# A change to a kernel

A Trainium2 kernel in Tile for eight cores. Each change is traced through the code before it is run; then its result is given, and at the end why.

## The inputs

From the reference program:

~~~python
D_MODEL = 2048
BATCH = 1
SEQ = 512
DEPTH = 1
MEM_LEN = 256
HEAD_DIM = 128
N_CONV_GROUPS = 4
CONV_W = N_CONV_GROUPS * HEAD_DIM
CONV_K = 31
N_FOX_HEADS = 8
FOX_W = N_FOX_HEADS * HEAD_DIM
N_MEM_HEADS = 4
MEM_W = N_MEM_HEADS * HEAD_DIM
MIX_W = CONV_W + FOX_W + MEM_W
Q_BLOCK = 128
EPS = 1e-6
FORGET_BIAS_INIT = 2.0
SPLITS = (
    CONV_W,
    2 * CONV_W,
    3 * CONV_W,
    3 * CONV_W + FOX_W,
    3 * CONV_W + 2 * FOX_W,
    3 * CONV_W + 3 * FOX_W,
    3 * CONV_W + 3 * FOX_W + N_FOX_HEADS,
    3 * CONV_W + 4 * FOX_W + N_FOX_HEADS,
    3 * CONV_W + 4 * FOX_W + N_FOX_HEADS + MEM_W,
)
D_IN = 3 * CONV_W + 4 * FOX_W + N_FOX_HEADS + 2 * MEM_W
kernel_name = "hybrid_conformer_fox_memory_layer"
_drawn_inputs = setup_float32
def setup_float32(seed: int = 0) -> dict:
    key = jax.random.key(0)
    ks = jax.random.split(key, 16)
    n = jax.random.normal
    f32 = jnp.float32
    return {
        "x": n(ks[0], (BATCH, SEQ, D_MODEL), f32),
        "mem": n(ks[1], (BATCH, MEM_LEN, D_MODEL), f32),
        "norm_g": 1.0 + 0.05 * n(ks[2], (DEPTH, D_MODEL), f32),
        "mem_norm_g": 1.0 + 0.05 * n(ks[3], (DEPTH, D_MODEL), f32),
        "w_in": n(ks[4], (DEPTH, D_MODEL, D_IN), f32) * D_MODEL ** -0.5,
        "b_f": FORGET_BIAS_INIT + 0.1 * n(ks[5], (DEPTH, N_FOX_HEADS), f32),
        "conv_w": n(ks[6], (DEPTH, CONV_K, CONV_W), f32) * CONV_K ** -0.5,
        "conv_b": 0.02 * n(ks[7], (DEPTH, CONV_W), f32),
        "conv_ln_g": 1.0 + 0.05 * n(ks[8], (DEPTH, CONV_W), f32),
        "conv_ln_b": 0.02 * n(ks[9], (DEPTH, CONV_W), f32),
        "w_conv_pw": n(ks[10], (DEPTH, CONV_W, CONV_W), f32) * CONV_W ** -0.5,
        "w_mem_kv": n(ks[11], (DEPTH, D_MODEL, 2 * MEM_W), f32) * D_MODEL ** -0.5,
        "w_out": n(ks[12], (DEPTH, MIX_W, D_MODEL), f32) * MIX_W ** -0.5,
        "final_g": 1.0 + 0.05 * n(ks[13], (D_MODEL,), f32),
    }
def setup_float32(seed=0):
    import zlib
    import numpy as np
    out = dict(_drawn_inputs(seed))
    spreads = {}
    factors = {'norm_g': 2.746,
     'mem_norm_g': 8.0,
     'b_f': 52.72,
     'conv_b': 7.977,
     'conv_ln_g': 5.575,
     'conv_ln_b': 36.416}
    for name, (base, spread) in spreads.items():
        noise = np.random.default_rng([zlib.crc32(name.encode()), seed]).standard_normal(out[name].shape)
        drawn = base * np.exp(spread * noise) if base else spread * noise
        out[name] = __import__('jax').numpy.asarray(drawn.astype(out[name].dtype))
    for name, factor in factors.items():
        out[name] = (out[name] * factor).astype(out[name].dtype)
    return out
def setup_inputs():
    return {k: jnp.asarray(v).astype(jnp.bfloat16) for k, v in setup_float32(0).items()}
~~~

## The kernel

This version passes the check below.

~~~python
from concourse import mybir
import concourse.bass as bass
from concourse.libnrt import PhysicalAddress, get_dma_mask_from_physical, logical_to_physical_core_id
BF = mybir.dt.bfloat16
F32 = mybir.dt.float32
I32 = mybir.dt.int32
ALU = mybir.AluOpType
ACTF = mybir.ActivationFunctionType
AX = mybir.AxisListType
ET = mybir.EngineType
EPS = 1e-6
AXES = ("core_a", "core_b", "hbm")
GROUPS = [list(range(8))]
D = 2048
FAR = 1e30
QSCALE = 128.0 ** -0.5
def input_shard_spec():
    return {
        "x": (None, None, AXES),
        "mem": (None, None, AXES),
        "norm_g": (None, AXES),
        "mem_norm_g": (None, AXES),
        "conv_w": (None, None, AXES),
        "conv_b": (None, AXES),
        "w_mem_kv": (None, None, AXES),
        "w_out": (None, None, AXES),
        "final_g": (AXES,),
    }
def kernel(tc, ins, outs):
    nc = tc.nc
    out = outs[0]
    V, A, P, T, SP = nc.vector, nc.scalar, nc.gpsimd, nc.tensor, nc.sync
    SYNC = mybir.DependencyInfo(mybir.DependencyClass.Sync, mybir.DependencyReason.DATA)
    with (
        tc.sbuf_pool(name="sb", bufs=1) as sb,
        tc.sbuf_pool(name="wk", bufs=2) as wk,
        tc.psum_pool(name="pp", bufs=2) as pp,
        tc.psum_pool(name="pm", bufs=4) as pm,
        tc.psum_pool(name="pz", bufs=1) as pz,
        tc.manual_schedule(engines={ET.PE, ET.DVE, ET.Activation, ET.Pool}),
    ):
        def st(shape, dt, name):
            return sb.tile(shape, dt, name=name, tag=name)
        def pmt(shape, dt, name):
            return pm.tile(shape, dt, name=name, tag="pm")
        xT = [st([128, 8, 512], BF, f"xT{i}") for i in range(2)]
        s_all = st([128, 8, 4], F32, "s_all")
        s_mem = st([128, 8, 2], F32, "s_mem")
        memT = [st([128, 8, 256], BF, f"memT{i}") for i in range(2)]
        u_all = st([128, 4, 64], BF, "u_all")
        cg_all = st([128, 4, 64], BF, "cg_all")
        f_all = st([128, 8, 2], BF, "f_all")
        kv_all = st([128, 8, 256], BF, "kv_all")
        mq_all = st([128, 8, 64], BF, "mq_all")
        yf_all = [st([128, 8, 128], BF, f"yf_all{i}") for i in range(4)]
        yc_all = st([128, 4, 8, 64], BF, "yc_all")
        ym_all = st([128, 4, 8, 64], BF, "ym_all")
        z_all = [st([128, 8, 256], BF, f"z_all{b}") for b in range(4)]
        zq = [st([128, 8, 4], BF, f"zq{b}") for b in range(4)]
        shared = [*xT, *xT, s_all, f_all, s_mem, *memT, u_all, cg_all, kv_all, mq_all, *yf_all, yc_all, ym_all, *z_all, *zq]
        xr = st([128, 4, 256], BF, "xr")
        gg = st([128, 4], BF, "gg")
        for i in range(2):
            SP.dma_start(out=xr[:, 2 * i:2 * i + 2, :], in_=ins["x"][0, i * 256:(i + 1) * 256, :].rearrange("(b p) c -> p b c", p=128))
            if i == 0:
                SP.dma_start(out=gg[:, 0:2], in_=ins["norm_g"][0, :].rearrange("(k p) -> p k", p=128))
        mr = st([128, 2, 256], BF, "mr")
        pida = A.partition_id()
        pid = SP.partition_id()
        w_in = ins["w_in"]
        late, late2, late3, late4 = [], [], [], []
        def wslice(dst, col, n):
            return SP.dma_start(out=dst, in_=w_in[0, :, bass.ds(col, n)].rearrange("(j p) c -> p j c", p=128))
        def whalf(eng, dst, col, n, kk):
            return eng.dma_start(out=dst[:, kk::2, :], in_=w_in[0, :, bass.ds(col, n)].rearrange("(r k p) c -> k p r c", k=2, p=128)[kk])
        def wt(n, name):
            return st([128, 16, n], BF, name)
        w_ab, w_q, w_k, w_v = wt(128, "w_ab"), wt(128, "w_q"), wt(128, "w_k"), wt(130, "w_v")
        w_cg, w_kv, w_mq, w_fg = wt(64, "w_cg"), wt(128, "w_kv"), wt(128, "w_mq"), wt(128, "w_fg")
        w_o = wt(256, "w_o")
        w_pw = st([128, 4, 512], BF, "w_pw")
        cw = st([128, 64], BF, "cw")
        gf = st([128, 256], BF, "gf")
        bf_t = st([128, 1], BF, "bf_t")
        cb_t = st([64, 1], BF, "cb_t")
        lng = st([128, 8], BF, "lng")
        V.memset(cw[:], 0.0)
        fc = st([128, 2, 8], BF, "fc")
        whalf(A, w_ab[:, :, 0:64], pida * 64, 64, 0)
        whalf(A, w_ab[:, :, 64:128], pida * 64 + 512, 64, 0)
        first = [whalf(SP, w_q[:], pid * 128 + 1536, 128, 0)]
        first.append(SP.dma_start(out=fc[:], in_=w_in[0, bass.ds(pid * 256, 256), 4608:4616].rearrange("(k p) c -> p k c", p=128)))
        second = [whalf(SP, w_k[:], pid * 128 + 2560, 128, 0),
                  whalf(SP, w_v[:, :, 0:128], pid * 128 + 3584, 128, 0)]
        third = [whalf(SP, w_ab[:, :, 0:64], pid * 64, 64, 1),
                 whalf(SP, w_ab[:, :, 64:128], pid * 64 + 512, 64, 1),
                 SP.dma_start(out=cw[0:31, :], in_=ins["conv_w"][0, :, :]),
                 whalf(SP, w_q[:], pid * 128 + 1536, 128, 1)]
        late.append(whalf(SP, w_k[:], pid * 128 + 2560, 128, 1))
        late.append(SP.dma_start(out=gg[:, 2:4], in_=ins["mem_norm_g"][0, :].rearrange("(k p) -> p k", p=128)))
        late.append(SP.dma_start(out=mr[:], in_=ins["mem"][0, :, :].rearrange("(b p) c -> p b c", p=128)))
        late.append(whalf(SP, w_v[:, :, 0:128], pid * 128 + 3584, 128, 1))
        late.append(SP.dma_start(out=cb_t[:], in_=ins["conv_b"][0, :].rearrange("(c o) -> c o", o=1)))
        late.append(wslice(w_cg[:], pid * 64 + 1024, 64))
        late.append(SP.dma_start(out=bf_t[:], in_=ins["b_f"][0:1, bass.ds(pid, 1)].to_broadcast([128, 1])))
        late.append(SP.dma_start(out=lng[:, 0:4], in_=ins["conv_ln_g"][0, :].rearrange("(p c) -> p c", c=4)))
        late.append(SP.dma_start(out=lng[:, 4:8], in_=ins["conv_ln_b"][0, :].rearrange("(p c) -> p c", c=4)))
        for kk, group in enumerate((late, late2)):
            group.append(SP.dma_start(out=w_kv[:, kk::2, :], in_=ins["w_mem_kv"][0, :, :].rearrange("(r k p) c -> k p r c", k=2, p=128)[kk]))
        late2.append(whalf(SP, w_mq[:], pid * 128 + 5640, 128, 0))
        late2.append(whalf(SP, w_mq[:], pid * 128 + 5640, 128, 1))
        late2.append(whalf(SP, w_fg[:], pid * 128 + 4616, 128, 0))
        late2.append(whalf(SP, w_fg[:], pid * 128 + 4616, 128, 1))
        late3.append(SP.dma_start(out=w_pw[:], in_=ins["w_conv_pw"][0, :, :].rearrange("(p c) o -> p c o", c=4)))
        late4.append(SP.dma_start(out=w_o[:, 0:4, :], in_=ins["w_out"][0, 0:512, :].rearrange("(p r) c -> p r c", r=4)))
        for i in range(4, 16, 4):
            late4.append(SP.dma_start(out=w_o[:, i:i + 4, :], in_=ins["w_out"][0, i * 128:i * 128 + 512, :].rearrange("(j p) c -> p j c", p=128)))
        late4.append(SP.dma_start(out=gf[:], in_=ins["final_g"][:].rearrange("(o c) -> o c", o=1).to_broadcast([128, 256])))
        def after(group, ev, why):
            for i in group:
                tc.add_manual_dep(i.ins, ev.ins.name, SYNC, reason=why)
        ident = st([128, 128], BF, "ident")
        P.memset(ident[:], 0.0)
        P.affine_select(out=ident[:], in_=ident[:], pattern=[[-1, 128]], compare_op=ALU.not_equal,
                        fill=1.0, base=0, channel_multiplier=1)
        cmask = st([128, 128], BF, "cmask")
        P.memset(cmask[:], 0.0)
        P.affine_select(out=cmask[:], in_=cmask[:], pattern=[[-1, 128]], compare_op=ALU.is_ge,
                        fill=FAR, base=0, channel_multiplier=1)
        onesf = st([128, 128], F32, "onesf")
        V.memset(onesf[:], 1.0)
        ones_m = st([128, 128], BF, "ones_m")
        V.memset(ones_m[:], 1.0)
        U4 = [st([128, 544], BF, f"U4{g}") for g in range(2)]
        V.memset(U4[0][:], 0.0)
        warm = st([128, 1], F32, "warm")
        A.activation(warm[:], onesf[:, 0:1], ACTF.Sqrt)
        gT = st([128, 4], F32, "gT")
        V.tensor_copy(gT[:, 0:2], gg[:, 0:2])
        with tc.collective(replica_groups=GROUPS, shared_outs=[t[:] for t in shared], sems=len(shared) - 5) as cc:
            sems = list(cc.sems)
            def together(*sends):
                sem = sems.pop(0)
                inc = sum(cc.remote_dma_broadcast_einops(dst, src, remote_sem=sem, **kw) for dst, src, kw in sends)
                cc.wait_inc(sem, inc, acquire=[dst for dst, _, _ in sends])
            def bcast(dst, src, **kw):
                together((dst, src, kw))
            ALL = dict(repeat="R p f -> S p R f")
            BLK = dict(repeat="R p c f -> S p c R f")
            ROWS = dict(rearrange="R (a b) (S f) -> S (R a) b f", sizes={"a": 16, "b": 4, "f": 64})
            ssq = st([128, 6], F32, "ssq")
            sqj = st([128, 256], BF, "sqj")
            xg = [st([128, 512], BF, f"xg{kk}") for kk in range(2)]
            ps_t = {(kk, h): pmt([128, 2, 128], BF, f"ps_t{kk}{h}") for kk in range(2) for h in range(2)}
            xev = []
            def xput(kk, h):
                xev.append(V.tensor_scalar(xg[kk][:, h * 256:(h + 1) * 256], ps_t[kk, h][:].rearrange("p b f -> p (b f)"),
                                gT[:, kk:kk + 1], None, ALU.mult))
                more = [(s_all[:].bitcast(I32), ssq[:, 0:4].bitcast(I32), ALL)] if (kk, h) == (0, 1) else []
                together(*more, (xT[kk][:, :, h * 256:(h + 1) * 256], xg[kk][:, h * 256:(h + 1) * 256], ALL))
            def xtr(kk, h):
                for b in (2 * h, 2 * h + 1):
                    T.transpose(ps_t[kk, h][:, b - 2 * h, :], xr[:, b, kk * 128:(kk + 1) * 128], ident[:])
            ps_wm = pz.tile([128, 512], F32, name="ps_wm", tag="pz1")
            def pe_warm(n):
                for i in range(n):
                    T.matmul(ps_wm[:], lhsT=ones_m[:], rhs=U4[0][:, 0:512], start=True, stop=True)
            pe_warm(3)
            pidt = T.partition_id()
            below = "a core index is below 8, so its quarter is 0 or 1"
            half, flip = [nc.s_assert_within(v >> 2, 0, 1, skip_runtime_bounds_check_because=below) for v in (pidt, 7 - pidt)]
            xtr(0, 0)
            xtr(0, 1)
            pe_warm(7)
            for b in range(2):
                A.activation(sqj[:], xr[:, b, :], ACTF.Square, accum_out=ssq[:, b:b + 1])
            xput(0, 0)
            after(first, xev[-1], "x goes first")
            sqk = st([128, 256], BF, "sqk")
            for b in range(2, 4):
                V.tensor_tensor_reduce(out=sqk[:], in0=xr[:, b, :], in1=xr[:, b, :], scale=1.0, scalar=0.0,
                                       op0=ALU.mult, op1=ALU.add, accum_out=ssq[:, b:b + 1])
            V.memset(U4[1][:], 0.0)
            xput(0, 1)
            after(second, xev[-1], "x goes first")
            ones32 = st([1, 512], F32, "ones32")
            V.memset(ones32[:], 1.0)
            id32 = st([128, 128], F32, "id32")
            V.tensor_copy(id32[:], ident[:])
            e4 = st([128, 32], BF, "e4")
            for t in range(4):
                V.tensor_copy(e4[32 * t:32 * t + 32, :], ident[32 * t:32 * t + 32, 32 * t:32 * t + 32])
            def mm(ps, w, src, lo, hi):
                for i in range(lo, hi):
                    kk, r = i // 8, i % 8
                    T.matmul(ps, lhsT=w[:, 2 * r + kk, :], rhs=src[kk][:, r, :], start=(i == 0), stop=(i == 15))
            def proj(w, name, lo=0, hi=16, ps=None):
                if ps is None:
                    ps = pp.tile([128, 512], F32, name=name, tag="pp")
                mm(ps[:], w, xT, lo, hi)
                return ps
            ps_ab = [pz.tile([128, 256], F32, name=f"ps_ab{h}", tag=f"pz{h}") for h in range(2)]
            def abmm(kk, h):
                for r in range(8):
                    T.matmul(ps_ab[h][:], lhsT=w_ab[:, 2 * r + kk, :], rhs=xT[kk][:, r, h * 256:(h + 1) * 256],
                             start=(kk == 0 and r == 0), stop=(kk == 1 and r == 7))
            ps_q = [pp.tile([128, 256], F32, name=f"ps_q{h}", tag="pp") for h in range(2)]
            def qmm(kk, h):
                for r in range(8):
                    T.matmul(ps_q[h][:], lhsT=w_q[:, 2 * r + kk, :], rhs=xT[kk][:, r, h * 256:(h + 1) * 256],
                             start=(kk == 0 and r == 0), stop=(kk == 1 and r == 7))
            ps_v = [pmt([128, 2, 129], F32, f"ps_v{hb}") for hb in range(2)]
            ps_R = pmt([128, 512], F32, "ps_R")
            ps_k = pmt([128, 512], F32, "ps_k")
            def vproj(b, kk):
                for r in range(8):
                    T.matmul(ps_v[b // 2][:, b % 2, :], lhsT=xT[kk][:, r, b * 128:(b + 1) * 128],
                             rhs=w_v[:, 2 * r + kk, 0:129], start=False, stop=(kk == 1 and b % 2 == 1 and r == 7))
            abmm(0, 0)
            xtr(1, 0)
            xtr(1, 1)
            for ps in ps_v:
                T.matmul(ps[:].rearrange("p b f -> p (b f)"), lhsT=ones_m[:], rhs=U4[0][:, 0:258], start=True, stop=False)
            qmm(0, 0)
            abmm(0, 1)
            qmm(0, 1)
            fs = st([128, 8, 2], BF, "fs")
            A.activation(fs[:], fc[:].rearrange("p k c -> p c k"), ACTF.Copy)
            bcast(f_all[:].rearrange("p r k -> p (r k)").bitcast(I32).rearrange("p (r f) -> p r f", r=8), fs[:].rearrange("p c k -> p (c k)").bitcast(I32),
                  rearrange="R p (S f) -> S p R f", sizes={"f": 1})
            A.activation(w_v[:, :, 128], f_all[:].rearrange("p r k -> p (r k)"), ACTF.Copy)
            xput(1, 0)
            after(third, xev[-1], "x goes first")
            rc = st([128, 4], F32, "rc")
            V.reduce_sum(rc[:, 0:4], s_all[:].rearrange("p r f -> p f r"), axis=AX.X)
            V.tensor_scalar(rc[:, 0:4], rc[:, 0:4], 1.0 / D, EPS, ALU.mult, ALU.add)
            A.activation(rc[:, 0:4], rc[:, 0:4], ACTF.Sqrt)
            A.activation(warm[:], onesf[:, 0:1], ACTF.Tanh)
            V.reciprocal(rc[:, 0:4], rc[:, 0:4])
            dg = st([128, 2, 4, 128], BF, "dg")
            rcb = st([128, 4], BF, "rcb")
            rcl = st([128, 4], F32, "rcl")
            V.tensor_copy(rcb[:], rc[:])
            V.tensor_tensor(out=rcl[:], in0=rc[:], in1=rcb[:], op=ALU.subtract)
            for i, part in enumerate((rcb, rcl)):
                V.tensor_tensor(out=dg[:, i], in0=ident[:].unsqueeze(1).to_broadcast([128, 4, 128]),
                                in1=part[:].unsqueeze(2).to_broadcast([128, 4, 128]), op=ALU.mult)
            rch = st([128, 4], F32, "rch")
            V.tensor_scalar(rch[:], rc[:], 0.5, None, ALU.mult)
            xput(1, 1)
            after(late, xev[-1], "x goes first")
            for b in range(4):
                P.memset(z_all[b][:, 1:8, :].bitcast(I32), 0)
                P.memset(zq[b][:, 1:8, :].bitcast(I32), 0)
            cbc = st([128, 512], F32, "cbc")
            P.partition_broadcast(cbc[:, 0:8], onesf[0:1, 0:8])
            proj(w_k, "ps_k", 0, 8, ps_k)
            for b in range(4):
                vproj(b, 0)
            for i in range(2):
                T.matmul(ps_R[:], lhsT=ones_m[:], rhs=dg[:, i].rearrange("p b f -> p (b f)"), start=(i == 0), stop=(i == 1))
            R = st([128, 512], F32, "R")
            A.activation(R[:], ps_R[:], ACTF.Copy)
            idkv = st([128, 384], BF, "idkv")
            V.tensor_copy(idkv[:, 0:128], ident[:])
            cw4 = st([128, 2, 4, 32], BF, "cw4")
            V.tensor_copy(cw4[:], cw[:].rearrange("k (g c) -> k g c", g=2).unsqueeze(2).to_broadcast([128, 2, 4, 32]))
            abmm(1, 0)
            qmm(1, 0)
            abmm(1, 1)
            ps_cw = pz.tile([128, 2, 32], F32, name="ps_cw", tag="pz0")
            for g in range(2):
                T.matmul(ps_cw[:, g, :], lhsT=cw4[:, g, :, :].rearrange("k t c -> k (t c)"), rhs=ident[:, 0:32], start=True, stop=True)
            qmm(1, 1)
            ab = wk.tile([128, 512], F32, name="ab", tag="g")
            th = wk.tile([64, 512], F32, name="th", tag="t")
            u = st([64, 512], BF, "u")
            def gate_a(h):
                sl = slice(h * 256, (h + 1) * 256)
                V.tensor_tensor(out=ab[64:128, sl], in0=ps_ab[h][64:128, :], in1=R[64:128, sl], op=ALU.mult)
                A.activation(th[:, sl], ab[64:128, sl], ACTF.Tanh, scale=0.5)
                V.tensor_tensor(out=ab[0:64, sl], in0=ps_ab[h][0:64, :], in1=R[0:64, sl], op=ALU.mult)
            def gate_b(h):
                sl = slice(h * 256, (h + 1) * 256)
                V.scalar_tensor_tensor(out=u[:, sl], in0=th[:, sl], scalar=1.0, in1=ab[0:64, sl], op0=ALU.add, op1=ALU.mult)
                for g in range(2):
                    for t in range(4):
                        dst, src = U4[g][32 * t:32 * t + 32, h * 256 + 30 - t:h * 256 + 286 - t], u[32 * g:32 * g + 32, sl]
                        if 4 * g + t < 5:
                            V.tensor_copy(dst, src)
                        else:
                            A.activation(dst, src, ACTF.Copy)
            gate_a(0)
            gate_b(0)
            gate_a(1)
            cwT = st([128, 2, 8], F32, "cwT")
            for t in range(4):
                V.tensor_copy(cwT[32 * t:32 * t + 32, :, :], ps_cw[32 * t:32 * t + 32, :, t::4])
            taps = st([128, 16, 32], BF, "taps")
            V.tensor_tensor(out=taps[:], in0=e4[:].unsqueeze(1).to_broadcast([128, 16, 32]),
                            in1=cwT[:].rearrange("p g j -> p (g j)").unsqueeze(2).to_broadcast([128, 16, 32]), op=ALU.mult)
            gate_b(1)
            ps_mt = pz.tile([128, 2, 256], BF, name="ps_mt", tag="pz1")
            proj(w_k, "ps_k", 8, 16, ps_k)
            for kk in range(2):
                for b in range(2):
                    T.transpose(ps_mt[:, kk, b * 128:(b + 1) * 128], mr[:, b, kk * 128:(kk + 1) * 128], ident[:])
            V.tensor_copy(gT[:, 2:4], gg[:, 2:4])
            mg = [st([128, 256], BF, f"mg{kk}") for kk in range(2)]
            for kk in range(2):
                V.tensor_scalar(mg[kk][:], ps_mt[:, kk, :], gT[:, 2 + kk:3 + kk], None, ALU.mult)
            for b in range(2):
                A.activation(sqj[:], mr[:, b, :], ACTF.Square, accum_out=ssq[:, 4 + b:5 + b])
            ps_c = pz.tile([128, 256], F32, name="ps_c", tag="pz0")
            for jj in range(8):
                for h in range(2):
                    for g in range(2):
                        T.matmul(ps_c[h * 64 + g * 32:h * 64 + g * 32 + 32, :], lhsT=taps[:, g * 8 + jj, :],
                                 rhs=U4[g][:, 4 * jj + h * 256:4 * jj + h * 256 + 256], start=(jj == 0), stop=(jj == 7))
            cb32 = st([64, 1], F32, "cb32")
            V.tensor_copy(cb32[:], cb_t[:])
            u_c = st([64, 512], BF, "u_c")
            for h in range(2):
                ev = V.tensor_scalar(u_c[:, h * 256:(h + 1) * 256], ps_c[h * 64:(h + 1) * 64, :], 0.5, cb32[:, 0:1], ALU.mult, ALU.add)
            msem = sems.pop(0)
            whole = dict(remote_sem=msem, repeat="R p f -> S p R f")
            inc = cc.remote_dma_broadcast_einops(s_mem[:].bitcast(I32), ssq[:, 4:6].bitcast(I32), **whole)
            inc += cc.remote_dma_broadcast_einops(memT[0][:], mg[0][:], **whole)
            bcast(u_all[:], u_c[:], **ROWS)
            inc += cc.remote_dma_broadcast_einops(memT[1][:], mg[1][:], **whole)
            cc.wait_inc(msem, inc, acquire=[s_mem[:], memT[0][:], memT[1][:]])
            after(late2, ev, "u goes first")
            qT = st([128, 512], BF, "qT")
            for h in range(2):
                sl = slice(h * 256, (h + 1) * 256)
                V.scalar_tensor_tensor(out=qT[:, sl], in0=ps_q[h][:], scalar=-QSCALE, in1=R[:, sl], op0=ALU.mult, op1=ALU.mult)
            kT = st([128, 512], BF, "kT")
            V.tensor_tensor(out=kT[:], in0=ps_k[:], in1=R[:], op=ALU.mult)
            v_sb = st([128, 4, 128], BF, "v_sb")
            fz = st([128, 4], F32, "fz")
            bf32 = st([128, 1], F32, "bf32")
            V.tensor_copy(bf32[:], bf_t[:])
            ln32 = st([128, 8], F32, "ln32")
            V.tensor_copy(ln32[:], lng[:])
            vproj(0, 1)
            vproj(1, 1)
            for b in range(2):
                A.activation(v_sb[:, b, :], ps_v[0][:, b, 0:128], ACTF.Copy, scale=rch[:, b:b + 1])
            V.tensor_tensor(out=fz[:, 0:2], in0=ps_v[0][:, :, 128], in1=rc[:, 0:2], op=ALU.mult)
            vproj(2, 1)
            vproj(3, 1)
            ps_m = pmt([128, 128], F32, "ps_m")
            for c in range(4):
                T.matmul(ps_m[:, 0:64], lhsT=ones_m[:], rhs=u_all[:, c, :], start=(c == 0), stop=(c == 3))
            ud = st([128, 4, 64], F32, "ud")
            mu = st([128, 64], F32, "mu")
            usq = st([128, 4, 64], BF, "usq")
            V.tensor_tensor(out=fz[:, 2:4], in0=ps_v[1][:, :, 128], in1=rc[:, 2:4], op=ALU.mult)
            V.tensor_scalar(fz[:], fz[:], bf32[:, 0:1], None, ALU.add)
            na = st([128, 4], F32, "na")
            V.scalar_tensor_tensor(out=na[:], in0=fz[:], scalar=-1.0, in1=fz[:], op0=ALU.mult, op1=ALU.min)
            V.tensor_scalar(mu[:], ps_m[:, 0:64], -1.0 / 512, None, ALU.mult)
            V.tensor_tensor(out=ud[:], in0=u_all[:], in1=mu[:].unsqueeze(1).to_broadcast([128, 4, 64]), op=ALU.add)
            V.tensor_tensor(out=usq[:], in0=ud[:], in1=ud[:], op=ALU.mult)
            rm = st([128, 2], F32, "rm")
            V.reduce_sum(rm[:], s_mem[:].rearrange("p r f -> p f r"), axis=AX.X)
            V.tensor_scalar(rm[:], rm[:], 1.0 / D, EPS, ALU.mult, ALU.add)
            ee = st([128, 4], F32, "ee")
            A.activation(ee[:], na[:], ACTF.Exp)
            ln = st([128, 4], F32, "ln")
            A.activation(ln[:], ee[:], ACTF.Ln, bias=1.0)
            A.activation(rm[:], rm[:], ACTF.Ln)
            for b in range(2, 4):
                A.activation(v_sb[:, b, :], ps_v[1][:, b - 2, 0:128], ACTF.Copy, scale=rch[:, b:b + 1])
            lf = st([128, 4], F32, "lf")
            V.scalar_tensor_tensor(out=lf[:], in0=fz[:], scalar=0.0, in1=ln[:], op0=ALU.min, op1=ALU.subtract)
            ps_cg = pp.tile([128, 256], F32, name="ps_cg", tag="pp")
            for i in range(16):
                kk, r = i // 8, i % 8
                for h in range(2):
                    T.matmul(ps_cg[h * 64:(h + 1) * 64, :], lhsT=w_cg[:, 2 * r + kk, :], rhs=xT[kk][:, r, h * 256:(h + 1) * 256],
                             start=(i == 0), stop=(i == 15))
            for c in range(4):
                T.matmul(ps_m[:, 64:128], lhsT=ones_m[:], rhs=usq[:, c, :], start=(c == 0), stop=(c == 3))
            rv = st([128, 64], F32, "rv")
            V.tensor_scalar(rv[:], ps_m[:, 64:128], 1.0 / 512, EPS, ALU.mult, ALU.add)
            A.activation(rv[:], rv[:], ACTF.Ln)
            A.activation(rm[:], rm[:], ACTF.Exp, scale=-0.5)
            A.activation(rv[:], rv[:], ACTF.Exp, scale=-0.5)
            cg = st([64, 512], BF, "cg")
            for h in range(2):
                V.tensor_tensor(out=cg[:, h * 256:(h + 1) * 256], in0=ps_cg[h * 64:(h + 1) * 64, :],
                                in1=R[h * 64:(h + 1) * 64, h * 256:(h + 1) * 256], op=ALU.mult)
            csem = sems.pop(0)
            inc = cc.remote_dma_broadcast_einops(cg_all[:], cg[:], remote_sem=csem, **ROWS)
            PT = st([128, 4, 512], BF, "PT")
            nm = st([128, 4], F32, "nm")
            rl = st([128, 4], F32, "rl")
            pes = [None] * 4
            pss = [None] * 4
            def scores(qb):
                n = (qb + 1) * 128
                ps_s = pmt([128, 512], F32, f"ps_s{qb}")
                T.matmul(ps_s[:, 0:n], lhsT=qT[:, qb * 128:n], rhs=kT[:, 0:n], start=True, stop=False)
                T.matmul(ps_s[:, qb * 128:n], lhsT=ident[:], rhs=cmask[:], start=False, stop=True)
                pss[qb] = ps_s
            def soft(qb):
                n = (qb + 1) * 128
                ps_s = pss[qb]
                s_sb = wk.tile([128, 512], F32, name="s_sb", tag="s_sb", bufs=4)
                V.tensor_tensor_reduce(out=s_sb[:, 0:n], in0=cbc[:, 0:n], in1=ps_s[:, 0:n], scale=1.0, scalar=3.0e38,
                                       op0=ALU.add, op1=ALU.min, accum_out=nm[:, qb:qb + 1])
                pe = wk.tile([128, 512], BF, name="pe", tag="pe", bufs=4)
                A.activation(pe[:, 0:n], s_sb[:, 0:n], ACTF.Exp, scale=-1.0, bias=nm[:, qb:qb + 1], accum_out=rl[:, qb:qb + 1])
                pes[qb] = pe
            def normp(qb):
                n = (qb + 1) * 128
                if qb % 2 == 0:
                    V.reciprocal(rl[:, qb:qb + 2], rl[:, qb:qb + 2])
                if qb < 2:
                    V.tensor_scalar(pes[qb][:, 0:n], pes[qb][:, 0:n], rl[:, qb:qb + 1], None, ALU.mult)
                else:
                    A.activation(pes[qb][:, 0:n], pes[qb][:, 0:n], ACTF.Copy, scale=rl[:, qb:qb + 1])
            pps = [None] * 4
            def probsT(qb):
                ps_p = pmt([128, 4, 128], BF, f"ps_p{qb}")
                for kb in range(qb + 1):
                    T.transpose(ps_p[:, kb, :], pes[qb][:, kb * 128:(kb + 1) * 128], ident[:])
                pps[qb] = ps_p
            def putP(qb):
                V.tensor_copy(PT[:, 0:qb + 1, qb * 128:(qb + 1) * 128], pps[qb][:, 0:qb + 1, :])
            def rgate(src, name):
                t = st([128, 4, 64], F32, "t" + name)
                A.activation(t[:], src, ACTF.Tanh, scale=0.5)
                s_ = st([128, 4, 64], F32, "s" + name)
                V.scalar_tensor_tensor(out=s_[:], in0=t[:], scalar=1.0, in1=src, op0=ALU.add, op1=ALU.mult)
                return s_
            ps_kv = pp.tile([128, 256], F32, name="ps_kv", tag="pp")
            mm(ps_kv[:], w_kv, memT, 0, 2)
            ps_f = pmt([1, 512], F32, "ps_f")
            for b in range(4):
                T.transpose(ps_f[:, b * 128:(b + 1) * 128], lf[:, b:b + 1], id32[:])
            mm(ps_kv[:], w_kv, memT, 2, 16)
            crow = st([1, 512], F32, "crow")
            V.tensor_tensor_scan(out=crow[:], data0=ones32[:], data1=ps_f[:], initial=0.0, op0=ALU.mult, op1=ALU.add)
            P.partition_broadcast(cbc[:], crow[:])
            dgm = st([128, 2, 2, 128], BF, "dgm")
            rhi = st([128, 2], BF, "rhi")
            V.tensor_copy(rhi[:], rm[:])
            V.tensor_tensor(out=rm[:], in0=rm[:], in1=rhi[:], op=ALU.subtract)
            V.tensor_tensor(out=dgm[:, 0], in0=ident[:].unsqueeze(1).to_broadcast([128, 2, 128]),
                            in1=rhi[:].unsqueeze(2).to_broadcast([128, 2, 128]), op=ALU.mult)
            V.tensor_tensor(out=dgm[:, 1], in0=ident[:].unsqueeze(1).to_broadcast([128, 2, 128]),
                            in1=rm[:].unsqueeze(2).to_broadcast([128, 2, 128]), op=ALU.mult)
            scores(0)
            scores(1)
            ps_mq = proj(w_mq, "ps_mq", 0, 2)
            ps_Rm = pmt([128, 256], F32, "ps_Rm")
            for i in range(2):
                T.matmul(ps_Rm[:], lhsT=ones_m[:], rhs=dgm[:, i].rearrange("p b f -> p (b f)"), start=(i == 0), stop=(i == 1))
            Rm = st([128, 256], F32, "Rm")
            A.activation(Rm[:], ps_Rm[:], ACTF.Copy)
            soft(0)
            soft(1)
            V.tensor_tensor(out=idkv[:, 128:384], in0=ps_kv[:], in1=Rm[:], op=ALU.mult)
            proj(w_mq, "ps_mq", 2, 7, ps_mq)
            kv = st([128, 256], BF, "kv")
            ps_kt = pmt([128, 2, 128], F32, "ps_kt")
            for mb in range(2):
                T.matmul(ps_kt[:, mb, :], lhsT=idkv[:, bass.ds(half * (128 * (mb + 1)), 128)],
                         rhs=idkv[:, bass.ds(flip * (128 * (mb + 1)), 128)], start=True, stop=True)
            ev = A.activation(kv[:], ps_kt[:].rearrange("p b f -> p (b f)"), ACTF.Copy)
            inc += cc.remote_dma_broadcast_einops(kv_all[:], kv[:], remote_sem=csem, **ALL)
            cc.wait_inc(csem, inc, acquire=[cg_all[:], kv_all[:]])
            after(late3, ev, "keys go first")
            V.tensor_tensor(out=ud[:], in0=ud[:], in1=rv[:].unsqueeze(1).to_broadcast([128, 4, 64]), op=ALU.mult)
            V.tensor_tensor(out=ud[:], in0=ud[:], in1=ln32[:, 0:4].unsqueeze(2).to_broadcast([128, 4, 64]), op=ALU.mult)
            V.tensor_tensor(out=ud[:], in0=ud[:], in1=ln32[:, 4:8].unsqueeze(2).to_broadcast([128, 4, 64]), op=ALU.add)
            ut = st([128, 4, 64], F32, "ut")
            A.activation(ut[:], ud[:], ACTF.Tanh, scale=0.5)
            us = st([128, 4, 64], BF, "us")
            V.scalar_tensor_tensor(out=us[:], in0=ut[:], scalar=1.0, in1=ud[:], op0=ALU.add, op1=ALU.mult)
            normp(0)
            normp(1)
            proj(w_mq, "ps_mq", 7, 16, ps_mq)
            mq = st([128, 512], BF, "mq")
            ev = V.tensor_tensor(out=mq[:], in0=ps_mq[:], in1=R[:], op=ALU.mult)
            after(late4, ev, "queries go first")
            bcast(mq_all[:], mq[:], rearrange="R p (S f) -> S p R f", sizes={"f": 64})
            scores(2)
            scores(3)
            tgc = st([128, 4, 64], F32, "tgc")
            A.activation(tgc[:], cg_all[:], ACTF.Tanh, scale=0.5)
            soft(2)
            soft(3)
            sgc = st([128, 4, 64], F32, "sgc")
            V.scalar_tensor_tensor(out=sgc[:], in0=tgc[:], scalar=1.0, in1=cg_all[:], op0=ALU.add, op1=ALU.mult)
            normp(2)
            normp(3)
            ps_w = pz.tile([128, 4, 64], F32, name="ps_w", tag="pz1")
            def pconv():
                for co in range(4):
                    for ci in range(4):
                        T.matmul(ps_w[:, co, :], lhsT=w_pw[:, ci, co::4], rhs=us[:, ci, :], start=(ci == 0), stop=(ci == 3))
            def yconv():
                y_c = st([128, 4, 64], BF, "y_c")
                V.scalar_tensor_tensor(out=y_c[:], in0=ps_w[:], scalar=0.25, in1=sgc[:], op0=ALU.mult, op1=ALU.mult)
                bcast(yc_all[:], y_c[:], repeat="R p c f -> S p c R f")
            ps_fg = [pp.tile([128, 256], F32, name=f"ps_fg{h}", tag="pp") for h in range(2)]
            fg = wk.tile([128, 512], F32, name="fg", tag="g")
            ft = wk.tile([128, 512], F32, name="ft", tag="t")
            fo = st([128, 512], F32, "fo")
            y_f = st([128, 512], BF, "y_f")
            def fgmm(h, lo, hi):
                for i in range(lo, hi):
                    kk, r = i // 8, i % 8
                    T.matmul(ps_fg[h][:], lhsT=w_fg[:, 2 * r + kk, :], rhs=xT[kk][:, r, h * 256:(h + 1) * 256],
                             start=(i == 0), stop=(i == 15))
            def fgate(h):
                sl = slice(h * 256, (h + 1) * 256)
                V.tensor_tensor(out=fg[:, sl], in0=ps_fg[h][:], in1=R[:, sl], op=ALU.mult)
                A.activation(ft[:, sl], fg[:, sl], ACTF.Tanh, scale=0.5)
            fgmm(0, 0, 14)
            nm2 = st([128, 2], F32, "nm2")
            rl2 = st([128, 2], F32, "rl2")
            pe2 = st([128, 2, 256], BF, "pe2")
            PTm = st([128, 2, 2, 128], BF, "PTm")
            ps_ms = pmt([128, 2, 256], F32, "ps_ms")
            for h in range(4):
                t = h % 2
                T.matmul(ps_ms[t * 64:(t + 1) * 64, h // 2, :], lhsT=mq_all[:, h, :], rhs=kv_all[:, h, :], start=True, stop=True)
            V.reduce_max(nm2[:], ps_ms[:], axis=AX.X)
            V.tensor_scalar(nm2[:], nm2[:], -QSCALE, None, ALU.mult)
            for i in range(2):
                A.activation(pe2[:, i, :], ps_ms[:, i, :], ACTF.Exp, scale=QSCALE, bias=nm2[:, i:i + 1], accum_out=rl2[:, i:i + 1])
            fgmm(0, 14, 16)
            probsT(0)
            probsT(1)
            putP(0)
            putP(1)
            pconv()
            fgate(0)
            yconv()
            V.reciprocal(rl2[:], rl2[:])
            for i in range(2):
                V.tensor_scalar(pe2[:, i, :], pe2[:, i, :], rl2[:, i:i + 1], 0.5, ALU.mult, ALU.mult)
            fgmm(1, 0, 6)
            probsT(2)
            probsT(3)
            ps_o = [pp.tile([128, 256], F32, name="ps_o0", tag="pp"), pmt([128, 256], F32, "ps_o1")]
            def values(qb):
                for kb in range(qb + 1):
                    T.matmul(ps_o[qb // 2][:, (qb % 2) * 128:(qb % 2) * 128 + 128], lhsT=v_sb[:, kb, :],
                             rhs=PT[:, kb, qb * 128:(qb + 1) * 128], start=(kb == 0), stop=(kb == qb))
            def fox_o(h):
                sl = slice(h * 256, (h + 1) * 256)
                V.tensor_tensor(out=fo[:, sl], in0=fg[:, sl], in1=ps_o[h][:], op=ALU.mult)
            def fox_y(qb):
                sl = slice(qb * 128, (qb + 1) * 128)
                V.scalar_tensor_tensor(out=y_f[:, sl], in0=ft[:, sl], scalar=1.0, in1=fo[:, sl], op0=ALU.add, op1=ALU.mult)
                return yf_all[qb][:], y_f[:, sl], ALL
            values(0)
            values(1)
            fgmm(1, 6, 8)
            ps_mp = pmt([128, 2, 2, 128], BF, "ps_mp")
            for i in range(2):
                for mb in range(2):
                    T.transpose(ps_mp[:, mb, i, :], pe2[:, i, mb * 128:(mb + 1) * 128], ident[:])
            A.activation(PTm[:], ps_mp[:], ACTF.Copy)
            fox_o(0)
            together(fox_y(0))
            yf1 = fox_y(1)
            inc = cc.remote_dma_broadcast_einops(yf1[0], yf1[1], remote_sem=sems[0], **ALL)
            putP(2)
            putP(3)
            fgmm(1, 8, 13)
            def split(pool, tags, b):
                return [(pool.tile([128, hi - lo], F32, name=f"ps_z{b}{lo}", tag=t), lo, hi) for t, lo, hi in zip(tags, (0, 192), (192, 256))]
            ps_z = [split(pz, ("pz0", "pz1"), 0)]
            def zres(b):
                for part in ps_z[b]:
                    T.matmul(part[0][:], lhsT=ident[:], rhs=xr[:, b, part[1]:part[2]], start=True, stop=False)
            zres(0)
            ps_om = pmt([128, 4, 64], F32, "ps_om")
            for h in range(4):
                for mb in range(2):
                    T.matmul(ps_om[:, h, :], lhsT=kv_all[:, 4 + h, mb * 128:(mb + 1) * 128],
                             rhs=PTm[:, mb, h // 2, (h % 2) * 64:(h % 2) * 64 + 64], start=(mb == 0), stop=(mb == 1))
            sgm = rgate(mq_all[:, 4:8, :], "gm")
            y_m = st([128, 4, 64], BF, "y_m")
            V.tensor_tensor(out=y_m[:], in0=ps_om[:], in1=sgm[:], op=ALU.mult)
            inc += cc.remote_dma_broadcast_einops(ym_all[:], y_m[:], remote_sem=sems[0], **BLK)
            cc.wait_inc(sems.pop(0), inc, acquire=[yf1[0], ym_all[:]])
            fgmm(1, 13, 16)
            values(2)
            values(3)
            fgate(1)
            fox_o(1)
            together(fox_y(2), fox_y(3))
            A.activation(warm[:], onesf[:, 0:1], ACTF.Sqrt)
            ps_z.append(split(pp, ("pp", "pp"), 1))
            ps_z.append(split(pm, ("pm", "pm"), 2))
            ps_z.append(split(pm, ("pm", "pm"), 3))
            def zrow(b, part, src, base, last=False):
                ps, lo, hi = part
                for c in range(4):
                    T.matmul(ps[:], lhsT=src[:, c, 2 * b:2 * b + 2, :].rearrange("p r f -> p (r f)"),
                             rhs=w_o[:, base + c, lo:hi], start=False, stop=(last and c == 3))
            def zconv(b):
                if b:
                    zres(b)
                for part in ps_z[b]:
                    zrow(b, part, yc_all, 0)
            def zfox(b, part):
                ps, lo, hi = part
                for r in range(8):
                    T.matmul(ps[:], lhsT=yf_all[b][:, r, :], rhs=w_o[:, 4 + r, lo:hi], start=False, stop=False)
            def zsquare(b, i):
                ps, lo, hi = ps_z[b][i]
                zj = wk.tile([128, 256], BF, name="zj", tag="zj")
                A.activation(zj[:, lo:hi], ps[:], ACTF.Square, accum_out=zq[b][:, 0, 2 * i:2 * i + 2].bitcast(F32))
            def zgain(b, i):
                ps, lo, hi = ps_z[b][i]
                V.tensor_tensor(out=z_all[b][:, 0, lo:hi], in0=ps[:], in1=gf[:, lo:hi], op=ALU.mult)
            zsem = [[sems.pop(0) for _ in range(2)] for _ in range(4)]
            zloc = sems.pop(0)
            epst = st([128, 1], F32, "epst")
            V.memset(epst[:], EPS)
            def zmm(b):
                if b == 0:
                    for part in ps_z[b]:
                        zfox(b, part)
                    zconv(1)
                    zconv(2)
                for i, part in enumerate(ps_z[b]):
                    if b:
                        zfox(b, part)
                    zrow(b, part, ym_all, 12, last=True)
            def zsend(b):
                for arm in tc.SwitchCoreId([ET.Pool], n=256):
                    rank = arm.logical % 8
                    base = arm.logical - rank
                    phys = [logical_to_physical_core_id(base + r, arm.node_id_4 & 1, trn_type="TRN2") for r in range(8)]
                    masks = [get_dma_mask_from_physical(p, phys[0]) for p in phys]
                    to = PhysicalAddress.from_phys(phys[0])
                    values = [z_all[b][:]] if b == 0 else [z_all[b][:, :, 0:192], z_all[b][:, :, 192:256]]
                    pieces = [(zq[b][:], zsem[b][0])] + [(v, zsem[b][-1]) for v in values]
                    if rank == 0:
                        for sem in zsem[b]:
                            mine = [ap for ap, sm in pieces if sm is sem]
                            cc.wait_inc(sem, len(mine) * sum(m.bit_count() for m in masks[1:]), acquire=mine)
                    else:
                        for ap, sem in pieces:
                            cc.remote_dma(ap[:, rank, :].bitcast(I32), ap[:, 0, :].bitcast(I32), remote_sem=sem,
                                          pid=to.pnc, routing_id=to.rid, dma_engine_mask=masks[rank], local_sem=zloc)
                        if b == 3:
                            cc.wait_inc(zloc, 11 * masks[rank].bit_count(),
                                        acquire_for_writing=[t[:, 0, :] for t in (*z_all, *zq)], block_collective=True)
            obs, sds = [], []
            def total(b):
                s1 = wk.tile([128, 1], F32, name="s1", tag="s1", bufs=4)
                V.reduce_sum(s1[:], zq[b][:].bitcast(F32), axis=AX.XY)
                sds.append(s1)
            def root(b):
                A.activation(sds[b][:], sds[b][:], ACTF.Sqrt, scale=1.0 / D, bias=epst[:])
            def recip(b):
                V.reciprocal(sds[b][:], sds[b][:])
                obs.append(wk.tile([128, 8, 256], BF, name="ob", tag="ob", bufs=4))
            def final(b, lo, hi):
                V.tensor_scalar(obs[b][:, lo:hi, :], z_all[b][:, lo:hi, :], sds[b][:, 0:1], None, ALU.mult)
            zconv(0)
            zmm(0)
            zsquare(0, 0)
            zgain(0, 1)
            zgain(0, 0)
            zsquare(0, 1)
            zsend(0)
            zmm(1)
            zsquare(1, 0)
            zgain(1, 0)
            zsquare(1, 1)
            zgain(1, 1)
            zsend(1)
            zmm(2)
            total(0)
            root(0)
            recip(0)
            zsquare(2, 0)
            zsquare(2, 1)
            final(0, 0, 4)
            zgain(2, 0)
            zgain(2, 1)
            zsend(2)
            zconv(3)
            total(1)
            root(1)
            final(0, 4, 8)
            recip(1)
            final(1, 0, 8)
            total(2)
            zmm(3)
            zsquare(3, 0)
            zsquare(3, 1)
            root(2)
            zgain(3, 0)
            zgain(3, 1)
            zsend(3)
            recip(2)
            final(2, 0, 8)
            total(3)
            root(3)
            recip(3)
            final(3, 0, 2)
            final(3, 2, 8)
            with tc.If(pid == 0):
                for b, lo, hi in ((0, 0, 4), (0, 4, 8), (1, 0, 8), (2, 0, 8), (3, 0, 2), (3, 2, 8)):
                    SP.dma_start(out=out[0, b * 128:(b + 1) * 128, lo * 256:hi * 256], in_=obs[b][:, lo:hi, :].rearrange("p r c -> p (r c)"))
~~~

## The check

Each version is built for the chip and then run in the instruction-level simulator with its race detector on. The run must end, and the outputs must be finite and agree with the reference within bounds. A version can fail by a data race, a semaphore race, a deadlock, NaN or inf, wrong values, a read of memory that it has not written, or a refusal by the build. The simulator fills memory that was never written with NaN and refuses most reads of bytes that still belong to an earlier tile. Tile gives a tile its slot at its first write; tiles of one tag take their slots in the order in which the code first writes them, while other ready work may be reordered; a deadlock over slots is found when the kernel is built.

## Change 1, to the kernel above

~~~diff
--- before.py
+++ after.py
@@ -166,9 +166,6 @@
                 for i in range(n):
                     T.matmul(ps_wm[:], lhsT=ones_m[:], rhs=U4[0][:, 0:512], start=True, stop=True)
             pe_warm(3)
-            pidt = T.partition_id()
-            below = "a core index is below 8, so its quarter is 0 or 1"
-            half, flip = [nc.s_assert_within(v >> 2, 0, 1, skip_runtime_bounds_check_because=below) for v in (pidt, 7 - pidt)]
             xtr(0, 0)
             xtr(0, 1)
             pe_warm(7)
@@ -255,6 +252,9 @@
             cbc = st([128, 512], F32, "cbc")
             P.partition_broadcast(cbc[:, 0:8], onesf[0:1, 0:8])
             proj(w_k, "ps_k", 0, 8, ps_k)
+            pidt = T.partition_id()
+            below = "a core index is below 8, so its quarter is 0 or 1"
+            half, flip = [nc.s_assert_within(v >> 2, 0, 1, skip_runtime_bounds_check_because=below) for v in (pidt, 7 - pidt)]
             for b in range(4):
                 vproj(b, 0)
             for i in range(2):
@@ -373,7 +373,9 @@
             for b in range(2, 4):
                 A.activation(v_sb[:, b, :], ps_v[1][:, b - 2, 0:128], ACTF.Copy, scale=rch[:, b:b + 1])
             lf = st([128, 4], F32, "lf")
+            lrow = st([1, 512], F32, "lrow")
             V.scalar_tensor_tensor(out=lf[:], in0=fz[:], scalar=0.0, in1=ln[:], op0=ALU.min, op1=ALU.subtract)
+            A.dma_start(out=lrow[0:1, :].rearrange("o (b p) -> (o p) b", p=128), in_=lf[:])
             ps_cg = pp.tile([128, 256], F32, name="ps_cg", tag="pp")
             for i in range(16):
                 kk, r = i // 8, i % 8
@@ -437,12 +439,9 @@
                 return s_
             ps_kv = pp.tile([128, 256], F32, name="ps_kv", tag="pp")
             mm(ps_kv[:], w_kv, memT, 0, 2)
-            ps_f = pmt([1, 512], F32, "ps_f")
-            for b in range(4):
-                T.transpose(ps_f[:, b * 128:(b + 1) * 128], lf[:, b:b + 1], id32[:])
             mm(ps_kv[:], w_kv, memT, 2, 16)
             crow = st([1, 512], F32, "crow")
-            V.tensor_tensor_scan(out=crow[:], data0=ones32[:], data1=ps_f[:], initial=0.0, op0=ALU.mult, op1=ALU.add)
+            V.tensor_tensor_scan(out=crow[:], data0=ones32[:], data1=lrow[:], initial=0.0, op0=ALU.mult, op1=ALU.add)
             P.partition_broadcast(cbc[:], crow[:])
             dgm = st([128, 2, 2, 128], BF, "dgm")
             rhi = st([128, 2], BF, "rhi")
~~~

### Trace

1. Hunks, in order.
 - Hunk 1 removes `pidt`, `below` and `half, flip` from before `xtr(0, 0)`.
 - Hunk 2 puts the same three lines on the PE queue after `proj(w_k, "ps_k", 0, 8, ps_k)`.
 - Hunk 3 adds `lrow`, [1, 512] F32 (2 KiB per partition, bufs=1), and an ACT-queue DMA from `lf` [128, 4] into it.
 - Hunk 4 drops `ps_f` (tag "pm", 4 slots) and its four PE transposes. The scan's `data1` becomes `lrow[:]`.

2. Hunks 1 and 2: is either name read before its new place? The only uses are `idkv[:, bass.ds(half * (128 * (mb + 1)), 128)]` and its `flip` twin, in the `ps_kt` loop. That loop stands after `proj(w_mq, "ps_mq", 2, 7, ps_mq)`, well behind hunk 2. The values are unchanged: core 3 has half 0 and flip 1, core 5 has half 1 and flip 0. The id read falls between matmuls of the open `ps_k` group, but it writes no PSUM and no has_written bit. It closes.

3. Hunk 3, mapping. The destination `lrow[0:1, :].rearrange("o (b p) -> (o p) b", p=128)` has shape [128, 4] and strides of 1 and 128 elements. Source element (p, b) goes to `lrow[0, 128*b + p]`.
 - (0, 0) goes to 0, (127, 0) to 127, (0, 1) to 128, (64, 2) to 320, and (127, 3) to 511.
 - The old transpose wrote `lf[p, b]` to `ps_f[0, 128*b + p]`, the same place.
 - All 512 columns are named once, so no element is left NaN and none is written twice. Both sides are F32, so no cast is asked of the ACT queue.

4. Is that destination legal? Its leading dim has count 128 and a step of one element, all inside partition 0. The Trainium skill's SBUF page requires dim 0 to step exactly one row, but states this for compute engines. Its DMA page says the partition comes from dim 0 only, and faults a later dim that steps whole partitions. Here no dim steps a partition: the later step is 128 elements, and the furthest element is 511 of 512, inside the row. The source keeps its 128 partitions in dim 0. The skill does not say what a DMA does with a leading step smaller than a row. `o` has size 1, so merging `(o p)` is arithmetically exact. How the builder encodes this is not printed, so a refusal or a reading as 128 partitions remains possible.

5. Descriptors. The last dim is not contiguous, so there are 512 four-byte runs. Both slowest dims are 128, so k = 16 and each engine gets 32 runs plus the increment, far below 65,535. The passing load of `gg` from DRAM also has a strided last dim.

6. Ordering of the DMA. `lf` is written by `V.scalar_tensor_tensor(out=lf[:], ...)` just before. Tile tracks that write and makes the ACT queue wait for it. Could ACT then block DVE? `lf` needs `ln` and `fz`. `ln` is written by `A.activation(ln[:], ee[:], ACTF.Ln, bias=1.0)`, earlier on ACT, and the `fz` lines precede on DVE. No cycle. On ACT the next work is `rv`'s Ln, which only starts later.

7. Does the scan wait for the data? It reads `lrow[:]`, a Tile tile whose writer is the DMA, so the read-after-write dependency is generated with the full count. The rearranged view names the same tile. `lf` is bufs=1 and is not rewritten, so nothing overwrites the source in flight.

8. Scan operands. `ones32` and `lrow` are both [1, 512] F32 in SBUF at partition 0. Two SBUF inputs starting in one quadrant are permitted. `crow` keeps its shape, and `cbc` gets the same running sums. `id32` is now unread, but harmless.

9. Pool "pm" without `ps_f`. Taken as rotation, the tiles after `ps_v0`, `ps_v1`, `ps_k`, `ps_R` are m, s0, s1, Rm, kt, s2, s3, ms, p0 to p3, mp, om, o1, then the z parts.
 - `ps_kt` follows `ps_m`, whose last reader is the earlier `rv` line.
 - `ps_s2` follows `ps_s0`, freed by `soft(0)`; `ps_ms` follows `ps_Rm`, freed by the `Rm` copy.
 - `ps_mp` follows `ps_p0`, freed by `putP(0)`; `ps_o1` follows `ps_p2`, freed by `putP(2)` before `fox_o(1)`.
 - The last z part follows `ps_o1`, freed by `fox_o(1)`.
 Each release needs only PE work already issued. No deadlock.

10. Weighing. Values, order, slots and operand placement all close. The riskiest access is the ACT DMA into `lrow`: its target bytes are closed by `p=128` in the rearrange, with columns 0 to 511 inside the row, and its reader by Tile's dependency on `lrow`. What stays open is the sub-row leading step, where a build refusal would be the likeliest failure. The forecast is a pass with clear reserve on that point.

Verdict before the run: it passes the check (chance of passing: 58 in 100).

### Result

The version was refused by the build.

~~~text
ValueError: I-602: neuron-cc cannot compile the DMA traced at kernel.py:427. Its destination access pattern on lrow_600 is [[1, 128], [128, 4], [1, 1]] ([step, count] in elements, after Bass reshaped it to match the other side), starting at element 0. Dim 0 has a step of 1, but dim 0 on SB visits partitions, which are 512 elements apart in this tensor. To stay inside one partition, make that partition dim 0 with a count of 1 and put the steps in later dims, for example tile[p : p + 1, :].rearrange("o (a b) -> o a b", b=...). To visit several partitions, step a multiple of 512 elements, or issue one DMA for each step of dim 0.
~~~

## Trying a fix

Step 4 of the trace found this point and left a refusal open. The message's [[1, 128], [128, 4], [1, 1]] is the destination view of `lrow` in the added `A.dma_start`: merging `(o p)` makes the 128 columns dim 0 with step 1, where rows lie 512 elements apart. A count-1 partition dim must lead.

~~~diff
--- before.py
+++ after.py
@@ -376,5 +376,5 @@
             lrow = st([1, 512], F32, "lrow")
             V.scalar_tensor_tensor(out=lf[:], in0=fz[:], scalar=0.0, in1=ln[:], op0=ALU.min, op1=ALU.subtract)
-            A.dma_start(out=lrow[0:1, :].rearrange("o (b p) -> (o p) b", p=128), in_=lf[:])
+            A.dma_start(out=lrow[0:1, :].rearrange("o (b p) -> o p b", p=128), in_=lf[:])
             ps_cg = pp.tile([128, 256], F32, name="ps_cg", tag="pp")
             for i in range(16):
~~~

With `o` kept in front, dim 0 stays on partition 0 with count 1, and the steps of 1 and 128 run inside its row. Element (p, b) still lands at 128*b + p, 512 elements in all. The new risk is that the source has shape [128, 4] against [1, 128, 4], so the builder may ask for equal shapes or drop the leading dim again. Ordering and slots are untouched, so a narrow pass is expected. Chance of passing: 57 in 100.

The patched version was refused by the build.

~~~text
ValueError: Unable to balance aps with more than 3 dims for APs lrow_600 and lf_599 with shapes [1, 128, 4, 1] and [128, 4, 1, 1]; aps [[512, 1], [1, 128], [128, 4], [1, 1]] and [[4, 128], [1, 4], [1, 1], [1, 1]]
Generated at kernel.py:378
ant_traceback:   File "test.py", line 546, in test_kernel
_ret = kernel(tc, ins, outs)
File "kernel.py", line 378, in kernel
A.dma_start(out=lrow[0:1, :].rearrange("o (b p) -> o p b", p=128), in_=lf[:])
I-602: ACT DMACopy wait:S[DVE_88]>=70 wait:S[DMAHW4_88]>=48 out=[sym_ap(lrow_600)] in=[sym_ap(lf_599)] queue=qActDynamicHW mode=Copy oob_is_err=True cce_op=AluOpType.bypass single_packet=False ant_dge_precooked=False  update:S[DMAHW4_88]+=16 layer=timed_kernel
~~~

### A second try, on top of the first

The run shows that the first cause held but the patch fell short: the partition rule no longer refuses `lrow`, and a limit behind it now shows. The leading `o` and the unit dim for the strided column give `lrow_600` the shape [1, 128, 4, 1], steps 512, 1, 128 and 1. `lf_599` has [128, 4, 1, 1], and its 128 stands on dim 0 with step 4. The balancer takes no more than 3 dims. The patched `A.dma_start` sets this off. Splitting by `b` lowers the dim count. A repair has to give each DMA two sides of equal shape. A [1, 512] DRAM row does so: [128, 4] to its permuted view, then [1, 512] to `lrow`, both on ACT.

~~~diff
--- before.py
+++ after.py
@@ -38,4 +38,5 @@
         tc.psum_pool(name="pm", bufs=4) as pm,
         tc.psum_pool(name="pz", bufs=1) as pz,
+        tc.tile_pool(name="dr", bufs=1, space=bass.MemoryType.DRAM) as dr,
         tc.manual_schedule(engines={ET.PE, ET.DVE, ET.Activation, ET.Pool}),
     ):
@@ -376,5 +377,7 @@
             lrow = st([1, 512], F32, "lrow")
             V.scalar_tensor_tensor(out=lf[:], in0=fz[:], scalar=0.0, in1=ln[:], op0=ALU.min, op1=ALU.subtract)
-            A.dma_start(out=lrow[0:1, :].rearrange("o (b p) -> o p b", p=128), in_=lf[:])
+            lrow_d = dr.tile([1, 512], F32, name="lrow_d", tag="lrow_d")
+            A.dma_start(out=lrow_d[0:1, :].rearrange("o (b p) -> (o p) b", p=128), in_=lf[:])
+            A.dma_start(out=lrow[:], in_=lrow_d[:])
             ps_cg = pp.tile([128, 256], F32, name="ps_cg", tag="pp")
             for i in range(16):
~~~

The store needs three dims on each side, [128, 4, 1], and DRAM has no partition rule; the load pairs two [1, 512] rows. Element (p, b) reaches 128*b + p as before. Tile should make the load wait for the store's full count, and the scan for the load. ACT waits only for its own store, so no cycle arises. The main risk is the DRAM pool, which no printed line of the kernel has used. Chance of passing: 68 in 100.

The patched version passed the check.

The run confirms that the DRAM row removes both refusals and that nothing else in the change fails; hunks 1 and 2 were not tested alone, and the patched version was not run on a chip. It cures the fault, but gives up the single direct transfer. "A repair has to give each DMA two sides of equal shape" is not what the message reports: it limits the number of dims. Nor did the first try's run show that "the partition rule no longer refuses `lrow`" or that the limit lies behind that rule: the first message quotes the view "after Bass reshaped it", so the balancing comes before the partition check, and the first try stopped at the balancing. Nor does "ACT waits only for its own store" hold: its store first waits for DVE's `lf`.

## Why change 1 failed

The message states the deciding rule: on SBUF, dim 0 visits partitions, so its step is a whole number of rows or its count is 1. The Trainium skill's DMA page agrees that the DGE takes the partition from dim 0 only. Before the change the four PE transposes built the row in `ps_f`, so no DMA view had to turn partitions into columns.

The second rule came out in the first try: the builder cannot balance patterns of more than 3 dims. A strided last dim costs a unit dim on top of the three that `o p b` already has. In the patched version the store has its strided side in DRAM, where dim 0 is no partition walk, and the load is contiguous on both sides. The value still reaches 128b + p, so the patch cures the fault and the check is not merely silenced.

On a chip. The build refuses this version, so no program exists and nothing reaches a chip.

The trace in hindsight. Step 4 went wrong. It recalled that the partition comes from dim 0 only, yet wrote "no dim steps a partition: the later step is 128 elements". It tested the later dimension and left dim 0 as an open point, although it had itself written that dim 0 has a count of 128 and a step of one element. Its remark that `o` has size 1, "so merging `(o p)` is arithmetically exact", is true of flat element arithmetic, but an SBUF access pattern does not mean that.

Step 3 rests on the same flat indexing. Its column numbers are the intended ones, and the patched version keeps them, but they do not show that the pattern can be expressed on SBUF. Step 5's comparison with the `gg` load is true of the strided last dim, but it says nothing for this view: there the regrouped side is DRAM. Step 5 also counted runs and not dims, and so gave no warning of the limit that the first try met.

Step 10 named a build refusal at this very view as the likeliest failure, then forecast a pass. Its statement that the target bytes are closed by `p=128` in the rearrange repeats the error of step 4, because that same `p` is what fills dim 0. The order of the pool's tiles in step 9 holds on a recount; the rotation there is only assumed.

To carry over. When a DMA turns a column tile into a row, write out the SBUF side as [step, count] pairs after the rearrange, and require dim 0 to step whole rows or have a count of 1. A merge such as `(o p)` on a one-partition tile puts columns into the partition dimension. Then count the dims, with one more for a strided last dim, against the builder's limit of 3.
